# A change to a kernel

A Trainium2 kernel in raw Bass. Each change is traced through the code before it is run; then its result is given, and at the end why.

## The inputs

From the reference program:

~~~python
D_MODEL = 1024
BATCH = 1
SEQ = 1024
DEPTH = 1
D_CONV = D_MODEL
CONV_A_WIDTH = 31
D_RNN = 1536
N_RNN_HEADS = 16
RNN_HEAD_DIM = D_RNN // N_RNN_HEADS
CONV_B_WIDTH = 4
LRU_C = 8.0
D_FF = 4 * D_MODEL
EPS = 1e-6
SPLITS = (D_CONV, D_CONV, D_RNN, D_RNN, D_MODEL, D_MODEL)
D_IN = sum(SPLITS)
CHUNK = 64
GROUP_W = 512
N_GROUPS = 3
D_MIX = N_GROUPS * GROUP_W
H_A = 4
DH_A = GROUP_W // H_A
CONV_K = 4
POOL_WINDOWS = (2, 4, 8, 16)
N_POOL = len(POOL_WINDOWS)
DC_B = GROUP_W // N_POOL
H_C = 4
DH_C = GROUP_W // H_C
N_MEM = 256
_SIZES = (2 * GROUP_W, GROUP_W, GROUP_W, GROUP_W, 2 * H_A, GROUP_W, GROUP_W, GROUP_W, GROUP_W)
N_IN = sum(_SIZES)
_OFFS = tuple(int(v) for v in np.cumsum(_SIZES)[:-1])
_drawn_inputs = setup_inputs
def setup_inputs(seed=0):
    out = dict(first_inputs(seed))
    for name, value in second_inputs(seed + 1).items():
        if name != "x":
            out[name + "_2"] = value
    return out
def setup_inputs(seed=0):
    import zlib
    import numpy as np
    out = dict(_drawn_inputs(seed))
    spreads = {}
    factors = {'g_mix': 4.681,
     'conv_a_b': 3.622,
     'ln_g': 16.255,
     'ln_b': 26.858,
     'b_rg_a': 8.0,
     'b_rg_x': 8.0,
     'g_mlp': 3.041,
     'conv_b_2': 40.015,
     'mem_norm_g_2': 8.0,
     'mlstm_norm_g_2': 4.378,
     'pool_scale_2': 4.824}
    for name, (base, spread) in spreads.items():
        noise = np.random.default_rng([zlib.crc32(name.encode()), seed]).standard_normal(out[name].shape)
        drawn = base * np.exp(spread * noise) if base else spread * noise
        out[name] = __import__('jax').numpy.asarray(drawn.astype(out[name].dtype))
    for name, factor in factors.items():
        out[name] = (out[name] * factor).astype(out[name].dtype)
    return out
~~~

## The kernel

This version passes the check below. Parts that the changes do not touch are left out, as marked.

~~~python
import concourse.bass as bass
from concourse import mybir
from contextlib import ExitStack
F32 = mybir.dt.float32
F32R = mybir.dt.float32r
ALU = mybir.AluOpType
ACT = mybir.ActivationFunctionType
P = 128
HALF = 512
KB = 1024
SEQ = 1024
D = 1024
# ... lines 13 to 22 left out
N_MEM = 256
WINDOWS = (2, 4, 8, 16)
NT = SEQ // P
DT = D // P
BIG = 3.0e38
Z_VA, Z_GA, Z_XB, Z_GB, Z_SA, Z_SB = 0, D, 2 * D, 2 * D + D_RNN, 2 * D + 2 * D_RNN, 3 * D + 2 * D_RNN
Y_QK, Y_V, Y_O, Y_ZA = 0, 2 * GROUP, 3 * GROUP, 4 * GROUP
# ... lines 30 to 39 stand in the diff
NR = D_RNN // P
PAIRS = [(0, 0), (1, 0), (0, 1), (1, 1), (2, 1), (1, 2), (2, 2)]
FC = D_FF // D
NM = N_MEM // P
# ... lines 44 to 46 left out
class Points:
# ... lines 48 to 54 left out
    def up(self, sem, *points, by=1):
        self.count[sem] += by
        for point in points:
            assert not self.rehearsing or point not in self.known, point
            self.known[point] = (sem, self.count[sem])
        return self.sems[sem], by
    def at(self, *point):
        if self.rehearsing and point not in self.known:
            return next(iter(self.sems.values())), 0
        sem, value = self.known[point]
        return self.sems[sem], value
# ... lines 66 to 70 left out
    def wait_ge(self, sem, value):
        if self.past.get(id(sem), 0) < value:
            self.engine.wait_ge(sem, value)
            self.past[id(sem)] = value
# ... lines 75 to 83 left out
        before, self.names[i] = self.names[i], name
        return i, before
def build_program(nc, A, out):
    ctx = ExitStack()
    with ctx:
# ... lines 89 to 96 left out
        def sb(name, where, offset, shape, dt=F32):
            n = 4
            for s in shape[1:]:
                n *= s
            assert region[where] + offset + n <= ends[where], name
            return nc.alloc_sbuf_tensor_at(name, shape, dt, offset=region[where] + offset)
        def pair(name, where, offset, n, width=SEQ):
            return ([sb(f"{name}_hi{i}", where, offset + 8 * width * i, [P, width], F32R) for i in range(n)],
# ... lines 105 to 125 stand in the diff
            row += rows
        C = lambda name, j: par[:, offsets[name] + j:offsets[name] + j + 1]
        CH = lambda name, j: parh[:, offsets[name] + j:offsets[name] + j + 1]
# ... lines 129 to 133 left out
        w_in, w_b_out, w_a_out, w_o = A["w_in"][0], A["w_b_out"][0], A["w_a_out"][0], A["w_o"][0]
        w_1, w_2 = A["w_1"][0], A["w_2"][0]
        w_in2, w_kv, w_out2 = A["w_in_2"][0], A["w_mem_kv_2"][0], A["w_out_2"][0]
# ... lines 137 to 230 left out
        x_t = A["x_t"].rearrange("(j p) t -> p j t", p=P)
# ... lines 232 to 234 left out
        x_total = [sb(f"x_total{half}", "g", 64 * KB + 2048 * half, [P, HALF]) for half in range(2)]
        h = pair("h", "h", 0, DT)
# ... lines 237 to 245 stand in the diff
        def gate_pieces(g, n):
            w = (A["w_rg_a"][0], A["w_rg_x"][0])[n]
            for a, c in PAIRS:
                for q in range(4):
                    r0, r1 = max(q * HEAD, a * P), min((q + 1) * HEAD, (a + 1) * P)
                    c0, c1 = max(q * HEAD, c * P), min((q + 1) * HEAD, (c + 1) * P)
                    if r0 < r1 and c0 < c1:
                        yield (gate_w[n][r0 - a * P:r1 - a * P, PAIRS.index((a, c)), c0 - c * P:c1 - c * P],
# ... lines 254 to 280 left out
        g_final, norm_g = (par[:, offsets[n]:offsets[n] + DT] for n in ("g_final", "norm_g_2"))
# ... lines 282 to 297 left out
        bias = small[:, 80:82]
# ... lines 299 to 317 left out
        D_, K_, M_ = ([sb(f"{name}{n}", "g", o + 4096 * m + 2048 * n, [P, NH, P]) for n in range(2)]
# ... lines 319 to 330 left out
        last_hi, last_lo = (sb(f"last_{n}", "h", 52 * KB + 4096 * m, [P, NH, PAIR], F32R) for m, n in enumerate(("hi", "lo")))
        grow = sb("grow", "h", 60 * KB, [P, D])
        xc_view = xcol[:].rearrange("p (c h) -> p h c", h=NH)
        w_view, a_view = wcol[:].rearrange("p (h c) -> p h c", h=NH), acol[:].rearrange("p (h c) -> p h c", h=NH)
        mp_view = mprev[:].rearrange("p (h c) -> p h c", h=NH)
        part = small[:, 120:120 + 2 * NT].rearrange("p (t c) -> p t c", c=2)
        flat2 = lambda t: t[:].rearrange("p h t -> p (h t)")
        out_rows = out.rearrange("b (t p) d -> p (b t) d", p=P)
        SA_AT_SILU = [(0, 2), (0, 6), (1, 1)]
# ... lines 340 to 346 stand in the diff
        signals = ["pe_done", "act_done", "dve_done", "pool_done", "w_hi_done", "w_lo_done"]
        points = Points({n: ctx.enter_context(nc.semaphore(n)) for n in signals}
                        | {f"{n}_landed": ctx.enter_context(nc.semaphore(f"{n}_landed")) for n in landings})
        up, at, now = points.up, points.at, points.now
        place = {}
        def sync(sp):
            w = Once(sp)
            loaded = [0]
            def landed(name, *point):
                return up(f"{name}_landed", *point, by=16)
            def ahead(k):
                while loaded[0] <= min(k + 1, last_block):
# ... lines 359 to 364 left out
                    for n, ((c0, c1), src) in enumerate(pieces):
                        point = [("raw", i)] if n == len(pieces) - 1 else []
                        sp.dma_start(view[:, :, c0:c1], src).then_inc(*landed(f"raw{i % 2}", *point))
            def load_x(half, j):
# ... lines 369 to 375 stand in the diff
                    for m, (dst, src) in enumerate(pieces):
                        point = [("gate_w", g, n)] if m == len(pieces) - 1 else []
                        sp.dma_start(dst, src).then_inc(*landed(f"gate{n}", *point))
            sp.dma_start(par[:, 0:DT], A["par"][:, 0:DT]).then_inc(*landed("gain_in", ("g_mix",)))
# ... lines 380 to 392 stand in the diff
                w.wait_ge(*at("uc", j))
                sp.dma_start(uc_dram[j], u_in[j % 2][:, 0:SEQ]).then_inc(*landed(f"spill{j % 2}", ("spilled", j)))
            for g in range(NG):
                load_gates(g)
                if g:
                    spill(2 * g - 2)
                    spill(2 * g - 1)
# ... lines 400 to 405 stand in the diff
            ahead(number["ya", DT - 1] + 3)
            for j in range(DT):
                ahead(number["wo", j] + 2)
                for half in range(2):
# ... lines 410 to 414 left out
                    sp.dma_start(xcols[half][:], x_t[:, j, cut(half)]).then_inc(
# ... lines 416 to 418 left out
            sp.dma_start(mem_in[:], A["mem_2"][0].rearrange("(t p) d -> p t d", p=P)).then_inc(*landed("mem", ("mem_in",)))
            w.wait_ge(*at("cleared"))
            sp.dma_start(gates_raw[:, :, 0:NH], gate_cols(Y_G)).then_inc(*landed("gates"))
            sp.dma_start(gates_raw[:, :, 32:GW], gate_cols(Y_G + NH)).then_inc(*landed("gates", ("gates_in",)))
            sp.dma_start(rcnt[:], A["rcnt"]).then_inc(*landed("rcnt", ("rcnt",)))
            ahead(number["w2", FC - 1, DT - 1] + 2)
            sp.dma_start(bias[0:NH, 0:1], A["b_gates_2"][:, 0:NH].rearrange("l n -> n l")).then_inc(*landed("bias"))
            sp.dma_start(bias[32:32 + NH, 0:1], A["b_gates_2"][:, NH:2 * NH].rearrange("l n -> n l")).then_inc(
# ... lines 427 to 429 left out
            sp.dma_start(rows_dram[0], R(1)).then_inc(*landed("row_out"))
            w.wait_ge(*at("nb_row"))
            sp.dma_start(rows_dram[1], R(4)).then_inc(*landed("row_out"))
            sp.dma_start(mp_dram, mp4).then_inc(*landed("row_out", ("rows_out",)))
# ... lines 434 to 497 left out
        def tensor(pe):
# ... lines 499 to 506 left out
            def three_products(target, left, right, start, point=None, stop=True):
                (lh, ll), (rh, rl) = left, right
                pe.matmul(target, lh, rh, start=start, stop=False, skip_group_check=True)
                pe.matmul(target, lh, rl, start=False, stop=False, skip_group_check=True)
                last = pe.matmul(target, ll, rh, start=False, stop=stop and point is not None, skip_group_check=True)
                if point:
                    last.then_inc(*up("pe_done", *point))
            def block_product(k, name, right, right_name, half, c=0, kt=DT, k0=0, stop=True, used=True):
# ... lines 515 to 518 left out
                for n in range(kt):
                    w.wait_ge(*at(f"{right_name}_lo", k0 + n, half))
                    point = [name] + ([("used", k)] if used else []) if n == kt - 1 else None
                    three_products(b[:], (hi[:, n, cs], lo[:, n, cs]),
# ... lines 523 to 527 left out
            def add_block(key, right, right_name, kt):
                for c in range(2):
                    for half in range(2):
# ... lines 531 to 539 stand in the diff
                b = bank("x_sums", half)
                w.wait_ge(*at("x_total", DT - 1, half))
                for q in range(4):
# ... lines 543 to 549 stand in the diff
                together = [bank(*key, half) for key in keys]
                for n in range(DT):
# ... lines 552 to 554 left out
                    for key, b in zip(keys, together):
# ... lines 556 to 558 left out
                        point = [(*key, half)] + ([("used", k)] if half else []) if n == DT - 1 else None
                        three_products(b[:], (hi[:, n, :], lo[:, n, :]), (h[0][n][:, cut(half)], h[1][n][:, cut(half)]), n == 0, point)
# ... lines 561 to 574 stand in the diff
            x_blocks(FIRST[:2], 0)
            x_blocks(FIRST[2:], 0, x_sums)
# ... lines 577 to 581 left out
            for half in range(2):
                x_blocks([("xb", 0, t) for t in range(1, GT)], half, right_name="h")
            for g in range(NG):
# ... lines 585 to 604 left out
                for c4 in range(4):
                    add_block(("yb", g, c4), vg, f"vg{g}", GT)
            sum_users = ring.names[4:]
# ... lines 608 to 613 stand in the diff
            def var_sum(half):
                w.wait_ge(*at("sq_total", DT - 1, half))
                w.wait_ge(*at("free", *sum_users[2 + half]))
                pe.matmul(sum_banks[half][:], ones_sq[:], sq_total[:, cut(half)], start=True, stop=True).then_inc(
                    *up("pe_done", ("var_sum", half)))
# ... lines 619 to 637 left out
            def x1_sum(half):
                w.wait_ge(*at("square_total", DT - 1, half))
                pe.matmul(sum_banks[half][:], ones_sq[:], squares[half][:], start=True, stop=True, skip_group_check=True).then_inc(
                    *up("pe_done", ("square_sum", half)))
# ... lines 642 to 644 left out
            def stat_sums(half):
                w.wait_ge(*at("square_sums", DT - 1, half))
                for n in range(2):
                    for t in range(half * 4, half * 4 + 4):
                        last = pe.matmul(stat_bank[:, n * NT + t:n * NT + t + 1], square_sum[n][:, t * P:(t + 1) * P], ones[:, 0:1],
                                         start=True, stop=True, skip_group_check=True)
# ... lines 651 to 656 stand in the diff
                    turned = pe.transpose(b[:, q * P:(q + 1) * P], mem_in[:, q % 2, (j + q // 2) * P:(j + q // 2 + 1) * P], ident[:])
                turned.then_inc(*up("pe_done", ("mem_turned", j)))
            def key_block(c):
# ... lines 660 to 662 left out
                for n in range(DT):
                    w.wait_ge(*at("mn_lo", n))
                    three_products(b[:, 0:N_MEM], (hi[:, n, :], lo[:, n, :]), (mn[0][n][:], mn[1][n][:]), n == 0,
# ... lines 666 to 723 left out
            tiles_together([("gates",), ("u", 0)], 0, h3, "h3", lambda: factors(8, 1, "h3_scale", second_scale))
            block_product(number["u", 1], ("u", 1, 0), h3, "h3", 0, used=False)
            tiles_together([("gates",), ("u", 0)], 1, h3, "h3")
# ... lines 727 to 743 left out
            for c in range(NT):
                last = pe.transpose(b[:, c * NH:(c + 1) * NH], row[0][0:NH, c * P:(c + 1) * P], ident[0:NH, 0:NH])
# ... lines 746 to 752 left out
            for g in range(NH):
                for tp in range(NT // 2):
# ... lines 755 to 757 left out
                    for q in range(2):
                        last = pe.matmul(b[:, q * N_MEM:(q + 1) * N_MEM], qc[:, (2 * tp + q) * P:(2 * tp + q + 1) * P], km[:, g, :],
# ... lines 760 to 762 left out
                for tp in range(NT // 2):
                    b = bank("pt", g, tp)
                    w.wait_ge(*at("pr", g, tp))
                    for mt in range(NM):
                        for q in range(2):
                            last = pe.transpose(b[:, (mt * 2 + q) * P:(mt * 2 + q + 1) * P], pr[tp][:, q, mt * P:(mt + 1) * P], ident[:])
# ... lines 769 to 771 left out
                for half in range(2):
# ... lines 773 to 775 left out
                    for mt in range(NM):
                        last = pe.matmul(b[:], vm[:, mt, g * P:(g + 1) * P], pt[:, mt, cut(half)], start=mt == 0, stop=mt == NM - 1)
# ... lines 778 to 782 left out
            def turn_values(g):
                w.wait_ge(*at("v_copy", g, 1))
                for half in range(2):
                    b = bank("v_turn", g, half)
                    for q in range(4):
                        last = pe.transpose(b[:, q * P:(q + 1) * P], work[g % 2][:, (half * 4 + q) * P:(half * 4 + q + 1) * P], ident[:])
# ... lines 789 to 796 left out
            def front(c):
# ... lines 798 to 800 left out
                for g in range(NH):
                    last = pe.matmul(b[:, g * P:(g + 1) * P], k_all[:, g, tok], q_all[:, g, tok], start=True, stop=True)
                last.then_inc(*up("pe_done", ("qk_scores", c)))
                if c < NT - 1:
                    b = bank("k_turn", c)
                    for g in range(NH):
                        last = pe.transpose(b[:, g * P:(g + 1) * P], k_all[:, g, tok], ident[:])
                    last.then_inc(*up("pe_done", ("k_turned", c)))
            def back(c):
# ... lines 810 to 816 left out
                for g in range(NH):
                    gs = slice(g * P, (g + 1) * P)
                    last = pe.matmul(b[:, gs], v_tok[:, c, g, :], D_[n][:, g, :], start=True, stop=c == 0, skip_group_check=True)
                    if c:
                        last = pe.matmul(b[:, gs], state[:, g, :], M_[n][:, g, :], start=False, stop=True, skip_group_check=True)
                last.then_inc(*up("pe_done", ("num", c)))
                b = bank("den", c)
                last = pe.matmul(b[:], ones_sq[:], flat2(D_[n]), start=True, stop=c == 0, skip_group_check=True)
                if c:
                    for g in range(NH):
                        last = pe.matmul(b[:, g * P:(g + 1) * P], nstate[:, g:g + 1].broadcast_to([P, P]), M_[n][:, g, :],
# ... lines 828 to 837 left out
                for g in range(NH):
                    last = pe.matmul(stat_bank[:, g:g + 1], K_[n][:, g, :], ones[:, 0:1], start=True, stop=True)
# ... lines 840 to 845 left out
            def multiply_out(t):
                half, tok, own = t // 4, slice(t * P, (t + 1) * P), slice((t % 2) * P, (t % 2 + 1) * P)
                for m in range(2):
# ... lines 849 to 862 left out
                    for q in range(4):
                        w.wait_ge(*at("y1", 4 * m + q, half))
                        last = pe.matmul(b[:, q * P:(q + 1) * P], y1[4 * m + q][:, tok], ident[:], start=False, stop=q == 3,
# ... lines 866 to 886 left out
        def scalar(act):
# ... lines 888 to 898 left out
            def did(*point):
                return up("act_done", *point)
            def bank(*name):
                return banks[place[name]]
            def split_hi(name, hi, source, scale=1.0):
                act.activation(hi, source, ACT.Copy, scale=scale).then_inc(*did(name))
# ... lines 905 to 939 left out
            def xb_tile(g, t, halves=(0, 1)):
                j = g * GT + t
                for half in halves:
                    w.wait_ge(*(at("scaled", "xb", g, t, half) if ("xb", g, t) in FIRST else at("xb", g, t, half)))
                    w.wait_ge(*(at("xb_conv", j - 1) if j else at("xb_pad")))
                    act.activation(xb_in[:, PAD_B + half * HALF:PAD_B + (half + 1) * HALF], bank("xb", g, t, half)[:], ACT.Identity,
                                   bias=C("b_in", Z_XB // P + j)).then_inc(*did(("xb_in", j, half), ("free", "xb", g, t, half)))
                if 1 in halves:
                    ahead(number["xb", g, t] + 3)
            def gb_tile(g, t, halves=(0, 1)):
                j = g * GT + t
                for half in halves:
# ... lines 952 to 954 left out
                    act.activation(G[t][:, cut(half)], bank("gb", g, t, half)[:], ACT.Identity,
                                   bias=CH("b_in", Z_GB // P + j), scale=0.5).then_inc(*did(("G_in", j, half), ("free", "gb", g, t, half)))
# ... lines 957 to 962 left out
                elif g:
                    w.wait_ge(*at(f"vg{g - 1}_lo", GT - 1, 1))
                act.activation(T1[:], G[t][:], ACT.Square, scale=2.0 * 0.044715 ** 0.5).then_inc(*did(("G_square", j)))
                w.wait_ge(*at("G_cubic", j))
                act.activation(T1[:], T1[:], ACT.Tanh, scale=2.0 * 0.7978845608028654).then_inc(*did(("G_tanh", j)))
            def gate_tile(g, c):
                j = g * GT + c
                for half in range(2):
                    w.wait_ge(*at("gate", g, c, 0, half))
                    if c == 0:
                        w.wait_ge(*at("gelu", g * GT + GT - 1))
                    else:
                        w.wait_ge(*at(f"vg{g}_lo", c - 1, 1))
                    act.activation(T1[:, cut(half)], bank("gate", g, c, 0, half)[:], ACT.Tanh, bias=CH("b_rg_a", j), scale=0.5).then_inc(
                        *did(("r_tanh", j, half)))
                for half in range(2):
                    w.wait_ge(*at("gate", g, c, 1, half))
                    if j:
                        w.wait_ge(*at("scan", j - 1))
                    act.activation(T3[:, cut(half)], bank("gate", g, c, 1, half)[:], ACT.Tanh, bias=CH("b_rg_x", j), scale=0.5).then_inc(
                        *did(("i_tanh", j, half), ("free", "gate", g, c, 1, half)))
                w.wait_ge(*at("r_tanh", j, 1))
                w.wait_ge(*at("decay"))
                act.activation(T2[:], T1[:], ACT.Exp, scale=nsp4[:, j:j + 1], bias=nsp4[:, j:j + 1]).then_inc(*did(("a", j)))
                for half in range(2):
                    act.activation(bank("gate", g, c, 0, half)[:], T1[:, cut(half)], ACT.Exp, scale=nsp8[:, j:j + 1],
                                   bias=nsp8[:, j:j + 1]).then_inc(*did(("a_square", j, half)))
                w.wait_ge(*now("act_done"))
                act.activation(T1[:], T1[:], ACT.Tanh, scale=sp4[:, j:j + 1], bias=sp4[:, j:j + 1]).then_inc(*did(("a_tanh", j)))
                w.wait_ge(*at("free", "gate", g, c, 0, 1))
# ... lines 993 to 1002 stand in the diff
                    w.wait_ge(*at("va", j, half))
                    w.wait_ge(*(at("u_pad") if j < 2 else at("spilled", j - 2)))
                    act.activation(u_in[n][:, PAD_A + half * HALF:PAD_A + (half + 1) * HALF], bank("va", j, half)[:], ACT.Identity,
                                   bias=CH("b_in", Z_VA // P + j), scale=0.5).then_inc(*did(("va_half", j, half), ("free", "va", j, half)))
                ahead(number["va", j] + 3)
            def conv_gates(j):
                for half in range(2):
                    b = bank("ga", j, half)
                    w.wait_ge(*at("ga", j, half))
                    act.activation(b[:], b[:], ACT.Tanh, bias=CH("b_in", Z_GA // P + j), scale=0.5).then_inc(*did(("ga_tanh", j, half)))
                ahead(number["ga", j] + 3)
            def sb_tile(j, halves=(0, 1)):
                for half in halves:
                    b = bank("sb", j, half)
                    w.wait_ge(*at("sb", j, half))
                    act.activation(b[:], b[:], ACT.Tanh, bias=CH("b_in", Z_SB // P + j), scale=0.5).then_inc(*did(("sb_tanh", j, half)))
                if 1 in halves:
                    ahead(number["sb", j] + 3)
            def sa_tile(j):
                for half in range(2):
                    w.wait_ge(*at("sa", j, half))
                    w.wait_ge(*(at("mixed", j - STAGED, half) if j >= STAGED else at("uc", DT - 1)))
                    w.wait_ge(*at("yb", NG - 1, 3, 1, 1))
# ... lines 1026 to 1028 left out
            w.wait_ge(*at("par"))
# ... lines 1030 to 1045 left out
            for t in range(1, GT):
                xb_tile(0, t)
            w.wait_ge(*at("lam_min"))
            act.activation(small[:, 32:32 + NR], small[:, 16:16 + NR], ACT.Exp).then_inc(*did(("lam_exp",)))
# ... lines 1050 to 1061 stand in the diff
                    xb_tile(g + 1, 2)
                    gb_tile(g + 1, 0)
                else:
                    gate_tile(g, 0)
# ... lines 1066 to 1071 stand in the diff
                        sb_tile(j)
                for c4 in range(4):
                    ahead(number["yb", g, c4] + 3)
# ... lines 1075 to 1077 left out
            w.wait_ge(*at("yb", NG - 1, 3, 1, 1))
            for n, (j, half) in enumerate(by_half):
# ... lines 1080 to 1091 left out
            for half in range(2):
                for j in range(DT + 1):
                    if j < DT:
# ... lines 1095 to 1099 left out
                        act.activation(mean_banks[j % 2][:], uc[j][:, cut(half)], ACT.Tanh, bias=CH("ln_b", j), scale=0.5).then_inc(
# ... lines 1101 to 1343 left out
            def front(c):
# ... lines 1345 to 1356 left out
                if c:
                    w.wait_ge(*at("mprev"))
                    for g in range(NH):
                        act.activation(M_[n][:, g, :], M_[n][:, g, :], ACT.Exp, scale=-1.0,
                                       bias=mprev[:, g * NT + c:g * NT + c + 1]).then_inc(*did(("qa_exp", c, g)))
# ... lines 1362 to 1468 left out
        def vector(dve):
            w = Once(dve)
            split = [0]
            def ahead(k):
                while split[0] <= min(k, last_block):
# ... lines 1474 to 1479 left out
                    dve.tensor_tensor(lo, raw_, hi.bitcast(F32), ALU.subtract).then_inc(*up("w_lo_done", ("w", i)))
            def did(*point):
                return up("dve_done", *point)
# ... lines 1483 to 1486 left out
            def split_lo(name, lo, value, hi, *more):
                dve.tensor_tensor(lo, value, hi.bitcast(F32), ALU.subtract).then_inc(*did(name, *more))
            def scaled_lo(name, lo, value, scale, hi, *more):
                dve.scalar_tensor_tensor(lo, value, scale, hi.bitcast(F32), ALU.mult, ALU.subtract).then_inc(*did(name, *more))
            def mean(columns, name):
                v_ = stat[:, columns]
                dve.tensor_scalar(v_, v_, 1.0 / D, EPS, ALU.mult, ALU.add).then_inc(*did((f"{name}_mean",)))
            def inverse(columns, name):
# ... lines 1495 to 1501 stand in the diff
                dve.memset(u_in[n][:, 0:PAD_A], 0.0).then_inc(*did(*([("u_pad",)] if n else [])))
            def x_tiles(half, *tiles):
                for j in tiles:
                    w.wait_ge(*at("xg_hi", j, half))
                    scaled_lo(("xg_lo", j, half), h[1][j][:, cut(half)], x_in[:, j, cut(half)], C("g_mix", j), h[0][j][:, cut(half)])
# ... lines 1507 to 1513 left out
            def x_factors(half):
                columns = slice(half * 4, half * 4 + 4)
                w.wait_ge(*at("x_sum", half))
                dve.tensor_scalar(stat[:, columns], bank("x_sums", half)[:, 0:4], 1.0 / D, EPS, ALU.mult, ALU.add).then_inc(
                    *did((f"x{half}_mean",), ("free", "x_sums", half)))
                inverse(columns, f"x{half}")
            def x_scale(half):
                w.wait_ge(*at("x_scale", half))
                dve.tensor_copy(x_total[half][:], bank("x_scale", half)[:]).then_inc(*did(("free", "x_scale", half)))
# ... lines 1523 to 1534 left out
                    dve.scalar_tensor_tensor(x_z[j % 4][:], x_in[:, j, cut(half)], C("g_mix", j), x_total[half][:], ALU.mult,
                                             ALU.mult).then_inc(*did(("x_z", j, half)))
# ... lines 1537 to 1544 left out
            x_tiles(0, 4, 5)
            x_totals(0, 1, 2, 3)
# ... lines 1547 to 1553 stand in the diff
            x_totals(1, *range(1, DT))
            x_scale(0)
# ... lines 1556 to 1569 left out
            def xb_tile(g, t):
# ... lines 1571 to 1573 left out
                if g:
                    w.wait_ge(*at("gate", g - 1, 1 if t == 0 else 2, 1, 1))
                for m in range(TAPS_B):
                    weight, source = C("conv_b_w", m * NR + j), xb_in[:, m:m + SEQ]
                    own()
                    if m == 0:
                        dve.tensor_scalar(v[t][:], source, weight, C("conv_b_b", j), ALU.mult, ALU.add).then_inc(*did())
# ... lines 1581 to 1583 left out
            def gb_tile(g, t):
# ... lines 1585 to 1587 left out
                dve.scalar_tensor_tensor(T1[:], T1[:], 1.0, G[t][:], ALU.add, ALU.mult).then_inc(*did(("G_cubic", j)))
                taps(1)
                w.wait_ge(*at("G_tanh", j))
                dve.scalar_tensor_tensor(G[t][:], T1[:], 1.0, G[t][:], ALU.add, ALU.mult).then_inc(*did(("gelu", j)))
            def gate_tile(g, c):
                j = g * GT + c
                for half in range(2):
                    w.wait_ge(*at("a_square", j, half))
                    w.wait_ge(*at("a_tanh", j))
                    dve.scalar_tensor_tensor(T1[:, cut(half)], bank("gate", g, c, 0, half)[:], 1.0, T1[:, cut(half)], ALU.add,
                                             ALU.mult).then_inc(*did(("free", "gate", g, c, 0, half)))
# ... lines 1599 to 1602 left out
                dve.memset(T1[:, 0:1], 0.5).then_inc(*did())
                own()
                dve.tensor_tensor(T3[:], T1[:], T3[:], ALU.mult).then_inc(*did())
                own()
                dve.tensor_tensor_scan(T1[:], T2[:], T3[:], 0.0, ALU.mult, ALU.add).then_inc(*did(("scan", j)))
                own()
                dve.tensor_tensor(T1[:], T1[:], G[c][:], ALU.mult).then_inc(*did(("lru", j), ("gated", g, c)))
# ... lines 1610 to 1617 stand in the diff
            def taps(n):
                n *= 1.75
                while n > 0 and tap[0] < started[0]:
                    j, s = tap
                    u, out_, i, kind = u_in[j % 2], u_in[j % 2][:, 0:SEQ], (s - 1) // 3, (s - 1) % 3
                    weight = lambda m: C("conv_a_w", m * DT + j)
# ... lines 1624 to 1627 left out
                    elif s > LAST:
                        if s == LAST + 1:
                            dve.scalar_tensor_tensor(out_[:, 0::2], evens[:, 0:HALF], C("conv_a_b", j), odds[:], ALU.add, ALU.add).then_inc(
# ... lines 1631 to 1651 left out
                            dve.tensor_scalar(both_[:], source, total, C("conv_a_b", j), ALU.mult, ALU.add).then_inc(*did())
# ... lines 1653 to 1692 left out
                    dve.scalar_tensor_tensor(yb[j][:, cut(half)], bank("sb", j, half)[:], 1.0, yb[j][:, cut(half)], ALU.add,
                                             ALU.mult).then_inc(*did(("m", j, half), ("free", "sb", j, half)))
# ... lines 1695 to 1700 left out
            lam = par[:, offsets["lam"]:offsets["lam"] + NR]
# ... lines 1702 to 1704 left out
            dve.tensor_tensor(lb, la, lam, ALU.min).then_inc(*did(("lam_min",)))
# ... lines 1706 to 1725 left out
            dve.tensor_scalar(sp4[:, 0:NR], la, LRU_C / 2, None, ALU.mult).then_inc(*did())
            dve.tensor_scalar(nsp4[:, 0:NR], la, -LRU_C / 2, None, ALU.mult).then_inc(*did())
            dve.tensor_scalar(nsp8, la, -LRU_C, None, ALU.mult).then_inc(*did(("decay",)))
            own()
            tap_pairs = par[:, offsets["conv_a_w"]:offsets["conv_a_w"] + 2 * NO * DT].rearrange("p (i k j) -> p i k j", k=2, j=DT)
            dve.tensor_tensor(tap_sums, tap_pairs[:, :, 0, :], tap_pairs[:, :, 1, :], ALU.add).then_inc(*did())
            for g in range(NG):
# ... lines 1733 to 1738 stand in the diff
                    taps(2)
                    gate_tile(g, 0)
                    taps(2)
# ... lines 1742 to 1747 stand in the diff
                    conv_input(2 * g + 1)
                    taps(2)
# ... lines 1750 to 1755 left out
                else:
                    gate_tile(g, 0)
                    taps(2)
# ... lines 1759 to 1764 stand in the diff
                    taps(6)
                    for j in range(EARLY):
# ... lines 1767 to 1772 stand in the diff
                taps(7)
            while tap[0] < DT:
                taps(1)
            w.wait_ge(*at("yb", NG - 1, 3, 1, 1))
# ... lines 1777 to 1816 left out
                    dve.scalar_tensor_tensor(uc[j][:, cut(half)], uc[j][:, cut(half)], C("ln_g", j), sum_banks[half][:], ALU.mult,
                                             ALU.mult).then_inc(*did(("z", j, half)))
# ... lines 1819 to 2087 left out
                    dve.scalar_tensor_tensor(t[:], b[:], CH("pool_scale_2", g), zb[:, cut(half)], ALU.mult, ALU.mult).then_inc(
                        *did(("yp_product", g, half), ("free", "pw", g, half)))
# ... lines 2090 to 2113 left out
                    dve.scalar_tensor_tensor(y1[j][:, cut(half)], x1[j][:, cut(half)], C("g_final", j), b[:], ALU.mult,
                                             ALU.mult).then_inc(*did(("y1_start", j, half), *([("free", "y1_scale", half)] if j == DT - 1 else [])))
# ... lines 2116 to 2161 left out
                        dve.tensor_scalar(to, source, weight, CH("conv_b_2", j), ALU.mult, ALU.add).then_inc(*did())
# ... lines 2163 to 2280 left out
                    dve.scalar_tensor_tensor(ov[:, g, :], ov[:, g, :], CH("mlstm_norm_g_2", g), qv[:, g, :], ALU.mult,
                                             ALU.mult).then_inc(*did())
# ... lines 2283 to 2304 left out
            for c in range(NT):
# ... lines 2306 to 2332 left out
                if c == 3:
                    w.wait_ge(*at("last_hi"))
                    split_lo(("last_lo",), last_lo[:], last_raw[:], last_hi[:])
# ... lines 2336 to 2342 left out
            for t in (6, 7):
                norm_start(t)
# ... lines 2345 to 2352 stand in the diff
            program(Rehearsal())
        points.begin()
# ... lines 2355 to 2360 left out
def kernel(**inputs):
# ... lines 2362 to 2365 left out
    arrays, A = {}, {}
    tokens = np.arange(P)
    rcnt = np.ones((P, 16 * NH), np.float32)
# ... lines 2369 to 2377 left out
    for name, a in [*inputs.items(), *constants.items()]:
        a = np.ascontiguousarray(a)
        arrays[f"in_{name}"] = a
        A[name] = nc.dram_tensor(f"in_{name}", a.shape, mybir.dt.from_np(a.dtype), kind="ExternalInput").ap()
# ... lines 2382 to 2385 left out
~~~

## The check

Each version is built for the chip and then run in the instruction-level simulator with its race detector on. The run must end, and the outputs must be finite and agree with the reference within bounds. A version can fail by a data race, a semaphore race, a deadlock, NaN or inf, wrong values, a read of memory that it has not written, or a refusal by the build. The simulator fills memory that was never written with NaN and refuses most reads of bytes that still belong to an earlier tile. The race detector takes semaphore waits and drains, with what follows from them, as order. Queue order serves between TensorE's matmuls and transposes, except in the row-tile case below; on another engine it does not order a compute instruction's write after an earlier compute instruction's read, whatever the distance. It also counts as data races, when nothing orders them, two engines on one PSUM bank and 32-partition quadrant, reads included; two matmuls from different row tiles of one tiling mode into one bank and quadrant; and two Pool instructions in which different Q7 cores both read or both write the same 16 partitions, the cores being counted from each operand's start partition. A wait on an engine's compute instruction covers its earlier compute instructions. Most reads of SBUF or PSUM bytes last written under another tensor's name are refused, padding included.

## Change 1, to the kernel above

~~~diff
--- before.py
+++ after.py
@@ -30,10 +30,10 @@
 Y_G = 5 * GROUP
 Y_U = Y_G + 2 * NH
 Y_ZB, Y_QC, Y_ZC = Y_U + GROUP, Y_U + 2 * GROUP, Y_U + 3 * GROUP
-PARAMS = [("g_mix", 8), ("b_in", 56), ("conv_a_b", 8), ("ln_g", 8), ("ln_b", 8), ("conv_b_b", 12),
-          ("b_rg_a", 12), ("b_rg_x", 12), ("lam", 12), ("conv_b_w", 48), ("conv_a_w", 248), ("g_mlp", 8),
-          ("g_final", 8), ("norm_g_2", 8), ("conv_w_2", 32), ("conv_b_2", 8), ("mlstm_norm_g_2", 4),
-          ("pool_scale_2", 4), ("mem_norm_g_2", 8)]
+PARAMS = [("g_mix", 8), ("b_in", 56), ("ln_b", 8), ("b_rg_a", 12), ("b_rg_x", 12), ("conv_w_2", 32), ("conv_b_2", 8),
+          ("mlstm_norm_g_2", 4), ("pool_scale_2", 4), ("conv_a_b", 8), ("ln_g", 8), ("conv_b_b", 12), ("lam", 12),
+          ("conv_b_w", 48), ("conv_a_w", 248), ("g_mlp", 8), ("g_final", 8), ("norm_g_2", 8), ("mem_norm_g_2", 8)]
+HALVED = 144
 ROWS = sum(n for _, n in PARAMS)
 assert ROWS == 4 * P
 NG, GT = D_RNN // (3 * P), 3
@@ -105,21 +105,22 @@
                     [sb(f"{name}_lo{i}", where, offset + 8 * width * i + 4 * width, [P, width], F32R) for i in range(n)])
         cut = lambda half: slice(half * HALF, (half + 1) * HALF)
         par = sb("par", "const", 0, [P, ROWS])
-        parh = sb("parh", "const", 2048, [P, ROWS])
-        ident = sb("ident", "const", 4096, [P, P])
-        ones = sb("ones", "const", 4608, [P, 8])
-        sp4 = sb("sp4", "const", 4640, [P, 16])
-        nsp4 = sb("nsp4", "const", 4704, [P, 16])
-        stat = sb("stat", "const", 4768, [P, 32])
-        small = sb("small", "const", 4896, [P, 192])
-        xcol = sb("xcol", "const", 5664, [P, 32])
-        mprev = sb("mprev", "const", 5792, [P, 32])
-        wcol = sb("wcol", "const", 5920, [P, 32])
-        acol = sb("acol", "const", 6048, [P, 32])
-        gcol = sb("gcol", "const", 6176, [P, 16])
-        rcnt = sb("rcnt", "const", 6240, [P, 64])
-        mask = sb("mask", "const", 6528, [P, P])
-        ones_sq = sb("ones_sq", "const", 7040, [P, P])
+        parh = sb("parh", "const", 2048, [P, HALVED])
+        ones = sb("ones", "const", 2624, [P, 8])
+        sp4 = sb("sp4", "const", 2656, [P, 16])
+        nsp4 = sb("nsp4", "const", 2720, [P, 16])
+        stat = sb("stat", "const", 2784, [P, 32])
+        small = sb("small", "const", 2912, [P, 192])
+        gate_hi = sb("gate_hi", "const", 3680, [P, 7, P], F32R)
+        ident = sb("ident", "const", 3680, [P, P])
+        ones_sq = sb("ones_sq", "const", 4192, [P, P])
+        xcol = sb("xcol", "const", 4704, [P, 32])
+        mprev = sb("mprev", "const", 4832, [P, 32])
+        wcol = sb("wcol", "const", 4960, [P, 32])
+        acol = sb("acol", "const", 5088, [P, 32])
+        gcol = sb("gcol", "const", 5216, [P, 16])
+        rcnt = sb("rcnt", "const", 5280, [P, 64])
+        mask = sb("mask", "const", 5536, [P, P])
         offsets, row = {}, 0
         for name, rows in PARAMS:
             offsets[name] = row
@@ -237,9 +238,11 @@
         yb = [sb(f"yb{j}", "y", 4096 * j, [P, SEQ]) for j in range(DT)]
         o = 0
         xb_in = sb("xb_in", "g", o, [P, SEQ + 32]); o += 4 * (SEQ + 32)
+        ident_x, ones_x = (sb(name, "g", o + 4096 * (t + 1), [P, P]) for t, name in enumerate(("ident_x", "ones_x")))
         v = [sb(f"v{t}", "g", o + 4096 * t, [P, SEQ]) for t in range(GT)]; o += 4096 * GT
         T1, T2, T3 = (sb(f"lru{i}", "g", o + 4096 * i, [P, SEQ]) for i in range(3)); o += 3 * 4096
-        gate_w = [sb(f"gate_w{n}", "g", o + 3584 * n, [P, len(PAIRS), P]) for n in range(2)]; o += 2 * 3584
+        gate_w = [sb(f"gate_w{n}", "g", o + 3584 * n, [P, len(PAIRS), P]) for n in range(2)]
+        gate_lo = sb("gate_lo", "g", o, [P, len(PAIRS), P], F32R); o += 2 * 3584
         G = [sb(f"gelu{t}", "g", o + 4096 * t, [P, SEQ]) for t in range(GT)]; o += 4096 * GT
         vg = pair("vg", "g", o, GT); o += 8192 * GT
         nsp8 = small[:, 144:144 + NR]
@@ -340,7 +343,7 @@
         by_half = [(j, half) for half in range(2) for j in range(DT)]
         add_keys = {"yb": GT, "ob": NH, "oc": NH}
         landings = (["par", "gain_in"] + [f"x{half}_{j}" for half in range(2) for j in range(0, DT, 2)] + ["raw0", "raw1"]
-                    + ["ident", "mask", "gate0", "gate1", "xc0", "xc1", "mem", "gates", "bias", "rcnt", "row_out", "mp", "last", "gain"]
+                    + ["ident", "ident_x", "mask", "gate0", "gate1", "xc0", "xc1", "mem", "gates", "bias", "rcnt", "row_out", "mp", "last", "gain"]
                     + [f"{n}{i}" for n in ("mb", "nb") for i in range(2)] + [f"sz_in{p}" for p in range(NP)]
                     + ["sz_out0", "sz_out1"] + [f"out{n}" for n in range(NT)] + [ "spill0", "spill1"]
                     + [f"uc{j}" for j in range(KEPT)])
@@ -369,7 +372,7 @@
                 sp.dma_start(x_in[:, j:j + 2, cut(half)], x_t[:, j:j + 2, cut(half)]).then_inc(*landed(f"x{half}_{j}", ("x_in", j, half)))
             def load_gates(g):
                 for n in range(2):
-                    w.wait_ge(*at("gate_w_clear", n))
+                    w.wait_ge(*at("gate_w_clear", 0, g) if not n else at("gate_w_clear", 1))
                     if g:
                         w.wait_ge(*at("gate", g - 1, 2, n, 1))
                     pieces = list(gate_pieces(g, n))
@@ -380,13 +383,12 @@
             for j in range(0, DT, 2):
                 load_x(0, j)
                 ahead(0)
-            sp.dma_start(ident[:], A["ident"]).then_inc(*landed("ident", ("ident",)))
+            sp.dma_start(ident_x[:], A["ident"]).then_inc(*landed("ident_x", ("ident_x",)))
             sp.dma_start(par[:, DT:], A["par"][:, DT:]).then_inc(*landed("par", ("par_in",)))
             load_x(1, 0)
             ahead(1)
             for j in range(2, DT, 2):
                 load_x(1, j)
-            sp.dma_start(mask[:], A["mask"]).then_inc(*landed("mask", ("mask",)))
             ahead(number["xb", 0, 2] + 3)
             def spill(j):
                 ahead(number["va", j + 2] + 1)
@@ -400,6 +402,8 @@
                 ahead(number["yb", g, 3] + 1)
             w.wait_ge(*at(f"vg{NG - 1}_lo", GT - 1, 1))
             w.wait_ge(*at("gate", NG - 1, GT - 1, 1, 1))
+            sp.dma_start(ident[:], A["ident"]).then_inc(*landed("ident", ("ident",)))
+            sp.dma_start(mask[:], A["mask"]).then_inc(*landed("mask", ("mask",)))
             for j in range(KEPT):
                 w.wait_ge(*at("spilled", j))
                 sp.dma_start(uc[j][:], uc_dram[j]).then_inc(*landed(f"uc{j}", ("reloaded", j)))
@@ -531,9 +535,11 @@
                         block_product(number[key], (*key, c, half), right, right_name, half, c=c, kt=kt, used=(c, half) == (1, 1))
             def spread(column, half, name, b=None):
                 b = b or bank(name, half)
+                unit = ident_x if name == "x_scale" else ident
+                w.wait_ge(*at("ident_x" if name == "x_scale" else "ident"))
                 for q in range(4):
                     t = half * 4 + q
-                    last = pe.matmul(b[:, q * P:(q + 1) * P], stat[:, column + t:column + t + 1].broadcast_to([P, P]), ident[:],
+                    last = pe.matmul(b[:, q * P:(q + 1) * P], stat[:, column + t:column + t + 1].broadcast_to([P, P]), unit[:],
                                      start=True, stop=True)
                 last.then_inc(*up("pe_done", (name, half)))
             def x_sums(half):
@@ -543,7 +549,6 @@
                     last = pe.matmul(b[:, q:q + 1], x_total[half][:, q * P:(q + 1) * P], ones[:, 0:1], start=True, stop=True)
                 last.then_inc(*up("pe_done", ("x_sum", half)))
             def x_spread(half):
-                w.wait_ge(*at("ident"))
                 w.wait_ge(*at(f"x{half}"))
                 spread(0, half, "x_scale")
             def x_blocks(keys, half, between=None, right_name="xg"):
@@ -561,14 +566,21 @@
             def gate_tile(g, c):
                 rows_ = [a for a, cc in PAIRS if cc == c]
                 for n in range(2):
-                    w.wait_ge(*at("gate_w", g, n))
+                    w.wait_ge(*(at("gate_w", g, n) if n else at("gate_lo", g)))
                     for half in range(2):
                         b = bank("gate", g, c, n, half)
                         for m, a in enumerate(rows_):
+                            if n == 0:
+                                w.wait_ge(*at("v_lo", g, a))
+                                i = PAIRS.index((a, c))
+                                three_products(b[:], (gate_hi[:, i, :], gate_lo[:, i, :]), (vg[0][a][:, cut(half)], vg[1][a][:, cut(half)]),
+                                               m == 0, [("gate", g, c, 0, half)] if m == len(rows_) - 1 else None)
+                                continue
                             w.wait_ge(*at("rnn_in", g, a))
                             last = pe.matmul(b[:], gate_w[n][:, PAIRS.index((a, c)), :], v[a][:, cut(half)], start=m == 0,
                                              stop=m == len(rows_) - 1)
-                        last.then_inc(*up("pe_done", ("gate", g, c, n, half)))
+                        if n:
+                            last.then_inc(*up("pe_done", ("gate", g, c, n, half)))
             def conv_blocks(j):
                 block(("va", j), h, "h")
                 block(("ga", j), h, "h")
@@ -608,6 +620,7 @@
             ring.names, ring.turn = ring.names[:4], 0
             def mean_sum(half):
                 w.wait_ge(*at("uc_total", DT - 1, half))
+                w.wait_ge(*at("ones_sq"))
                 w.wait_ge(*at("free", *sum_users[half]))
                 pe.matmul(mean_banks[half][:], ones_sq[:], uc_total[:, cut(half)], start=True, stop=True).then_inc(
                     *up("pe_done", ("mean_sum", half)))
@@ -651,6 +664,7 @@
                 last.then_inc(*up("pe_done", ("stat", half)))
             def turn_memory(j):
                 b = bank("mem", j)
+                w.wait_ge(*at("ident"))
                 w.wait_ge(*at("mem_normed", 0))
                 w.wait_ge(*at("mem_normed", 1))
                 for q in range(4):
@@ -993,10 +1007,22 @@
                 act.activation(T1[:], T1[:], ACT.Sqrt, scale=0.25).then_inc(*did(("keep", j)))
                 if c == 2:
                     conv_values(2 * g + 1)
-                w.wait_ge(*at("lru", j))
+                if c != 1:
+                    gated(g, c)
+            def gated(g, c):
+                w.wait_ge(*at("lru", g * GT + c))
+                w.wait_ge(*at("gate", g, min(c + 1, GT - 1), 0, 1))
+                split_hi((f"vg{g}_hi", c), vg[0][c][:], T1[:])
+            def gate_inputs(g):
+                for t in range(GT):
+                    w.wait_ge(*at("rnn_in", g, t))
+                    if g:
+                        w.wait_ge(*at("yb", g - 1, 3, 1, 1))
+                    split_hi(("v_hi", g, t), vg[0][t][:], v[t][:])
+                w.wait_ge(*at("gate_w", g, 0))
                 if g:
-                    w.wait_ge(*at("yb", g - 1, 3, 1, 1))
-                split_hi((f"vg{g}_hi", c), vg[0][c][:], T1[:])
+                    w.wait_ge(*at("gate", g - 1, GT - 1, 0, 1))
+                split_hi(("gate_hi", g), gate_hi[:], gate_w[0][:])
             def conv_values(j):
                 n = j % 2
                 for half in range(2):
@@ -1050,12 +1076,14 @@
             for g in range(NG):
                 for t in range(1 if g else 2, GT):
                     gb_tile(g, t)
+                gate_inputs(g)
                 if g + 1 < NG:
                     conv_values(2 * g)
                     conv_gates(2 * g)
                     gate_tile(g, 0)
                     gate_tile(g, 1)
                     xb_tile(g + 1, 0)
+                    gated(g, 1)
                     gate_tile(g, 2)
                     conv_gates(2 * g + 1)
                     xb_tile(g + 1, 1)
@@ -1066,6 +1094,7 @@
                     gate_tile(g, 1)
                     conv_values(2 * g)
                     conv_gates(2 * g)
+                    gated(g, 1)
                     gate_tile(g, 2)
                     conv_gates(2 * g + 1)
                     for j in range(EARLY):
@@ -1495,7 +1524,7 @@
                 w.wait_ge(*at(f"{name}_root"))
                 dve.reciprocal(stat[:, columns], stat[:, columns]).then_inc(*did((name,)))
             dve.memset(ones[:], 1.0).then_inc(*did())
-            dve.memset(ones_sq[:], 1.0).then_inc(*did(("ones",)))
+            dve.memset(ones_x[:], 1.0).then_inc(*did(("ones",)))
             dve.memset(xb_in[:, 0:PAD_B], 0.0).then_inc(*did(("xb_pad",)))
             for n in range(2):
                 dve.memset(u_in[n][:, PAD_A + SEQ:], 0.0).then_inc(*did())
@@ -1547,7 +1576,7 @@
             x_tiles(0, 6, 7)
             ahead(2)
             w.wait_ge(*at("par_in"))
-            dve.tensor_scalar(parh[:], par[:], 0.5, None, ALU.mult).then_inc(*did(("par",)))
+            dve.tensor_scalar(parh[:], par[:, 0:HALVED], 0.5, None, ALU.mult).then_inc(*did(("par",)))
             x_totals(0, 4, 5, 6, 7)
             x_tiles(1, *range(DT))
             x_factors(0)
@@ -1610,8 +1639,17 @@
                 if c == 2:
                     ahead(number["va", 2 * g + 1] + 3)
                 taps(2)
+                if c != 1:
+                    gated(g, c)
+            def gated(g, c):
                 w.wait_ge(*at(f"vg{g}_hi", c))
                 split_lo((f"vg{g}_lo", c, 0), vg[1][c][:], T1[:], vg[0][c][:], (f"vg{g}_lo", c, 1))
+            def gate_inputs(g):
+                for t in range(GT):
+                    w.wait_ge(*at("v_hi", g, t))
+                    split_lo(("v_lo", g, t), vg[1][t][:], v[t][:], vg[0][t][:])
+                w.wait_ge(*at("gate_hi", g))
+                split_lo(("gate_lo", g), gate_lo[:], gate_w[0][:], gate_hi[:])
             tap = [0, 0]
             started = [0]
             LAST = 3 * NE
@@ -1733,6 +1771,7 @@
                 for t in range(1 if g else 2, GT):
                     gb_tile(g, t)
                     taps(4)
+                gate_inputs(g)
                 if g + 1 < NG:
                     taps(8)
                     conv_input(2 * g)
@@ -1742,6 +1781,7 @@
                     gate_tile(g, 1)
                     taps(2)
                     xb_tile(g + 1, 0)
+                    gated(g, 1)
                     taps(2)
                     gate_tile(g, 2)
                     taps(4)
@@ -1759,6 +1799,7 @@
                     gate_tile(g, 1)
                     conv_input(2 * g)
                     taps(3)
+                    gated(g, 1)
                     gate_tile(g, 2)
                     taps(5)
                     conv_input(2 * g + 1)
@@ -1767,6 +1808,8 @@
                         ahead(number["sb", j] + 3)
                         taps(1 if j else 5)
                 yb_blocks(g)
+            w.wait_ge(*at("gate", NG - 1, GT - 1, 0, 1))
+            dve.memset(ones_sq[:], 1.0).then_inc(*did(("ones_sq",)))
             for j in range(EARLY, DT - 2):
                 mix_gate(j)
                 ahead(number["sb", j] + 3)
@@ -2345,8 +2388,11 @@
                 norm_end(t)
         def gpsimd(pool):
             w = Once(pool)
-            for n in range(2):
-                pool.memset(gate_w[n][:], 0.0).then_inc(*up("pool_done", ("gate_w_clear", n)))
+            pool.memset(gate_w[0][:], 0.0).then_inc(*up("pool_done", ("gate_w_clear", 0, 0)))
+            pool.memset(gate_w[1][:], 0.0).then_inc(*up("pool_done", ("gate_w_clear", 1)))
+            for g in range(1, NG):
+                w.wait_ge(*at("gate", g - 1, GT - 1, 0, 1))
+                pool.memset(gate_w[0][:], 0.0).then_inc(*up("pool_done", ("gate_w_clear", 0, g)))
             w.wait_ge(*at("w1", FC - 1, DT - 1, 1))
             pool.memset(gates_raw[:], 0.0).then_inc(*up("pool_done", ("cleared",)))
         for program in (tensor, scalar, vector, gpsimd, sync):
~~~

### Trace

1. The diff, hunk by hunk.
- PARAMS is reordered and `HALVED = 144` is added.
- Const region: `parh` shrinks. `gate_hi` [P,7,P] F32R at 3680 lies over `ident`, `ones_sq`, `xcol` to `rcnt` and `mask`.
- `ident_x` and `ones_x` lie on `v[1]` and `v[2]`; `gate_lo` lies on `gate_w[0]`.
- There is a new landing `ident_x`.
- `load_gates` waits `gate_w_clear` per group; `ident` and `mask` load late.
- TensorE: `spread` picks its unit, gate n=0 uses `three_products`, and waits on `ones_sq` and `ident` are added.
- ScalarE and VectorE: `gated` is split off, `gate_inputs` is added, and `gated(g, 1)` is deferred.
- `ones_x` is set early, `ones_sq` late, and `parh` comes from `par[:, 0:HALVED]`.
- Pool clears `gate_w[0]` for each group.

2. Parameters. 8+56+8+12+12+32+8+4+4 = 144. The printed `CH` names (`b_in`, `ln_b`, `b_rg_a`, `b_rg_x`, `conv_b_2`, `mlstm_norm_g_2`, `pool_scale_2`) end at column 144 or below. `g_mix` stays at 0:8 for the first DMA.

3. Const bytes. `gate_hi` spans 3680 to 7264; the old region ended at 7552. `small` ends at 3680, so `nsp8`, `sp4` and `stat` stay outside `gate_hi`. `ones_x` is only written and carries the point `ones`.

4. Does the late `ident` or `mask` DMA overwrite `gate_hi` while it is read? It follows `w.wait_ge(*at("gate", NG - 1, GT - 1, 1, 1))`, issued on TensorE after the last n=0 products, and a wait covers the engine's earlier instructions. The `ones_sq` memset waits `("gate", 3, 2, 0, 1)`, the last reader, with NG = 1536/384 = 4. `mean_sum` waits `ones_sq`, and `var_sum` and `x1_sum` come later on TensorE. The readers of `mask` are left out.

5. `ident_x` on `v[1]`. It is read by `spread` for `x_scale` after its landing wait. VectorE writes `v[1]` in `xb_tile(0, 1)` from `xb_in`, which ScalarE fills after `("xb", 0, 1, half)`. That block is issued after the first `x_blocks` calls and the `x_spread` calls; lines 577 to 581 are left out.

6. `gate_lo` in place. `split_lo(("gate_lo", g), gate_lo[:], gate_w[0][:], gate_hi[:])` is a `tensor_tensor` over identical bytes, after `gate_hi` g, which is ScalarE's read of `gate_w[0]`. The Pool memset for g waits `("gate", g-1, 2, 0, 1)`, the DMA waits `("gate_w_clear", 0, g)`, and ScalarE waits `("gate_w", g, 0)`. Every byte ScalarE reads is rewritten under the name `gate_w0` first.

7. `vg` reuse. `v_hi` g waits `("yb", g-1, 3, 1, 1)`, and `v_lo` follows `v_hi`. Tile c reads rows a with (a, c) in PAIRS: c=0 reads 0 and 1, c=1 reads 0, 1 and 2, c=2 reads 1 and 2. Row 0 of `vg` is last read by gate (g,1,0,1), and rows 1 and 2 by (g,2,0,1). `min(c + 1, 2)` gives exactly these waits.

8. Cycles. `gated(g, 0)` waits gate (g,1,0,1), and `gated(g, 1)` waits (g,2,0,1). Those need banks from the ring; tile 0's banks are freed before `gated(g, 0)`, and tile 1's before `gated(g, 1)`. The TensorE order and the ring (lines 585 to 604) are left out, so no cycle can be shown.

9. The deferred `gated(g, 1)` keeps its result in `T1`. Who touches `T1` between `("lru", j)` and the split? On ScalarE only `xb_tile(g+1, 0)` or `conv_values`/`conv_gates` lie between, and they write `xb_in`, `u_in` and banks. On VectorE `taps` and `xb_tile` lie between, writing `u_in` and `v[0]`. ScalarE's `gate_tile(g, 2)` waits `(f"vg{g}_lo", 1, 1)` before writing `T1`, which closes it.

10. The same deferral moves ScalarE's `xb_tile(g + 1, 0)` ahead of the wait on `("lru", 3g+1)`. It waits `xb_conv` j-1 before writing `xb_in`, and that wait is unchanged. VectorE's `xb_tile(g+1, 0)` writes `v[0]` after `("gate", g, 1, 1, 1)`. The new readers of `v[0]` are ScalarE's `v_hi` and VectorE's own `v_lo`. Both precede gate (g,0,0) through `v_lo`, and `own()` covers the same-engine read. For t = 1 and 2 the wait on `("gate", g, 2, 1, 1)` does the same.

11. `T1` at the new neighbours. `gb_tile` on ScalarE writes `T1` after `vg{g-1}_lo` 2, and `gate_tile(g, 0)` waits `gelu`. `gate_inputs` does not touch `T1`.

12. Old waits removed. `("yb", g-1, 3, 1, 1)` moved into `gate_inputs`, earlier on the same engine. The `ident` wait left `x_spread`; every other `spread`, and `turn_memory`, now waits for it. The later transposes and the `multiply_out` identity products come after those on TensorE. Previously the `ident` DMA landed long before any use.

13. Same-engine write after write. ScalarE writes `vg[0][c]` as `v_hi`, then as `vg_hi`. Between them lie VectorE's `v_lo` and the TensorE gate point that `gated` waits on. VectorE rewrites `vg[1][c]` after `vg_hi`, which follows that same gate point. `gate_hi` g waits gate (g-1,2,0,1), which follows `gate_lo` g-1, VectorE's read of `gate_hi`.

14. Placement in the queues. ScalarE's `gate_inputs(g)` waits `("yb", g-1, 3, 1, 1)` and `("gate_w", g, 0)`. The last of the `yb` weights comes from `ahead(number["yb", g-1, c4] + 3)` at the end of the previous trip. SyncE issues `load_gates(g)` after `ahead(number["yb", g-1, 3] + 1)` and before the spills, so it needs nothing from trip g. VectorE's `gate_inputs(g)` follows its `gb_tile` calls. ScalarE's `gb_tile(g, t)` needs TensorE's `gb` blocks before the gates, as the queue order already required. For g=0, `rnn_in` 0 to 2 follow `xb_tile(0, t)`, which is issued earlier.

15. Values and operands. hi·hi + hi·lo + lo·hi replaces a float32 matmul, with the same three-product scheme as the other blocks. `start` is true only at m == 0, and the point lands on the last row. Zero padding splits into zero hi and zero lo. The F32R outputs come from ScalarE and VectorE, not from a DMA.

16. Weighing. No printed line shows a certain fault. The riskiest new access is the overwrite of `vg[0][c]` while the gate products read it, closed by `w.wait_ge(*at("gate", g, min(c + 1, GT - 1), 0, 1))`. The remaining risks rest on lines left out: a bank-ring cycle, the landing wait of the later `mask`, and the order around `ident_x`. The forecast is a pass.

Verdict before the run: it passes the check (chance of passing: 77 in 100).

### Result

The version passed the check. It also gave the right result on a Trainium2 chip.

## Why change 1 passed

A near version read memory that it had not written, or went out of bounds:

~~~text
RuntimeError: Attempt to read data for sbuf tensor gate_w0_122 (id: 79) accessed memory that's potentially conflicting with
  - gate_lo_124 (line 102, 
~~~

From that version to this one:

~~~diff
--- before.py
+++ after.py
@@ -373,5 +373,5 @@
             def load_gates(g):
                 for n in range(2):
-                    w.wait_ge(*at("gate_w_clear", n))
+                    w.wait_ge(*at("gate_w_clear", 0, g) if not n else at("gate_w_clear", 1))
                     if g:
                         w.wait_ge(*at("gate", g - 1, 2, n, 1))
@@ -2389,6 +2389,9 @@
         def gpsimd(pool):
             w = Once(pool)
-            for n in range(2):
-                pool.memset(gate_w[n][:], 0.0).then_inc(*up("pool_done", ("gate_w_clear", n)))
+            pool.memset(gate_w[0][:], 0.0).then_inc(*up("pool_done", ("gate_w_clear", 0, 0)))
+            pool.memset(gate_w[1][:], 0.0).then_inc(*up("pool_done", ("gate_w_clear", 1)))
+            for g in range(1, NG):
+                w.wait_ge(*at("gate", g - 1, GT - 1, 0, 1))
+                pool.memset(gate_w[0][:], 0.0).then_inc(*up("pool_done", ("gate_w_clear", 0, g)))
             w.wait_ge(*at("w1", FC - 1, DT - 1, 1))
             pool.memset(gates_raw[:], 0.0).then_inc(*up("pool_done", ("cleared",)))
~~~

The weakest place is `gate_lo`, allocated at the same offset as `gate_w[0]`. VectorE's `split_lo(("gate_lo", g), gate_lo[:], gate_w[0][:], gate_hi[:])` writes all seven [P, P] blocks under the name `gate_lo`. The DMAs from `gate_pieces` refill only the pieces of each block where a head's row and column ranges are both non-empty, and the rest is padding. ScalarE's `split_hi(("gate_hi", g), gate_hi[:], gate_w[0][:])` reads the whole tile.

The deciding rule comes from the check: most reads of bytes last written under another tensor's name are refused, padding included. The near version cleared `gate_w[0]` once. From g = 1 on, the padding was last written as `gate_lo`, which matches the message naming `gate_w0_122` and `gate_lo_124`. The message does not name the reader; it is likely ScalarE's split at g = 1.

This version repeats `pool.memset(gate_w[0][:], 0.0)` for g = 1 to 3. Each memset waits `("gate", g - 1, GT - 1, 0, 1)`, the last TensorE read of `gate_lo`. The loads wait `at("gate_w_clear", 0, g)`, so the zeros cannot land on fresh weights. `gate_w[1]` has no alias that is written during the gate groups, and one clear serves it.

In the near version the padding would hold 0 − 0 = 0, so its values on a chip would likely be right (not run). This version's chip run gave the right result.

The trace in hindsight. Step 6 decided it: it followed the chain from memset to DMA to split and found every byte rewritten under `gate_w0` before the read, which is what the near version lacked.

Step 9 is false in "On VectorE `taps` and `xb_tile` lie between". In the last group `conv_input(2 * g)` lies between instead of `xb_tile`; its body is left out. The step's lists of writes are also short: `taps` writes `both_` as well, and ScalarE's `xb_tile`, `conv_values` and `conv_gates` call `ahead`, whose body on that engine is left out.

Steps 4, 5, 8 and 14 rested partly on left-out lines: the readers of `mask`, the order around `ident_x`, the bank ring and the TensorE order. The pass settles these doubts for the simulated run: no cycle, no race and no refused read.

To carry over. When a tile is overwritten in place under a second name and later refilled by DMAs that cover only part of it, check that the uncovered bytes are rewritten under the first name on every trip. That clear has to wait for the alias's last reader, and where it also covers the bytes that the loads write, as here, the loads have to wait for the clear.
